# A change to a kernel

A Trainium2 kernel in Tile. Each change is traced through the code before it is run; then its result is given, and at the end why.

## The inputs

From the reference program:

~~~python
D_MODEL = 1024
BATCH = 1
SEQ = 512
DEPTH = 4
DEC_BATCH = 1
DEC_SEQ = 64
PAST_LEN = 512
CHUNK = 64
N_MIXERS = 3
N_HEADS = 16
N_KV_HEADS = 4
HEAD_DIM = 64
GQA_GROUP = N_HEADS // N_KV_HEADS
WINDOW = 128
WIN_CHUNKS = WINDOW // CHUNK
NUM_BUCKETS = 32
MAX_DISTANCE = 128
CONV_WIDTH = 31
MIX_BLOCK = 128
CMLP_GROUPS = 4
CMLP_DIM = 2 * D_MODEL
D_FF = 2816
FFN_CONV_WIDTH = 3
N_ATTN_LAYERS = (DEPTH + 2) // 3
N_CONV_LAYERS = (DEPTH + 1) // 3
N_CMLP_LAYERS = DEPTH // 3
RMS_EPS = 1e-6
LN_EPS = 1e-5
kernel_name = 'hybrid_chunk_causal_streaming_encoder_step'
~~~

The reference program's inputs, by name, type and shape:

~~~text
x_prompt: float32 [1, 512, 1024]
x_sample: float32 [1, 64, 1024]
cache_attn_k: float32 [2, 1, 128, 4, 64]
cache_attn_v: float32 [2, 1, 128, 4, 64]
state_conv: float32 [1, 1, 30, 1024]
state_ffn_conv: float32 [4, 1, 2, 5632]
rel_bias_table: float32 [32, 16]
norm_gain: float32 [4, 4, 1024]
attn_w_qkv: float32 [2, 1024, 1536]
attn_b_qkv: float32 [2, 1536]
attn_w_o: float32 [2, 1024, 1024]
attn_b_o: float32 [2, 1024]
attn_sinks: float32 [2, 16]
conv_w_pw1: float32 [1, 1024, 2048]
conv_b_pw1: float32 [1, 2048]
conv_w_dw: float32 [1, 31, 1024]
conv_b_dw: float32 [1, 1024]
conv_ln_g: float32 [1, 1024]
conv_ln_b: float32 [1, 1024]
conv_w_pw2: float32 [1, 1024, 1024]
conv_b_pw2: float32 [1, 1024]
cmlp_w_in: float32 [1, 1024, 4096]
cmlp_b_in: float32 [1, 4096]
cmlp_ln_g: float32 [1, 2048]
cmlp_ln_b: float32 [1, 2048]
cmlp_w_s: float32 [1, 4, 128, 128]
cmlp_b_s: float32 [1, 4, 128]
cmlp_w_out: float32 [1, 2048, 1024]
cmlp_b_out: float32 [1, 1024]
ffn_w_up: float32 [4, 1024, 5632]
ffn_w_dw: float32 [4, 3, 5632]
ffn_b_dw: float32 [4, 5632]
ffn_w_down: float32 [4, 2816, 1024]
~~~

## The kernel

This version passes the check below. Parts that the changes do not touch are left out, as marked.

~~~python
from contextlib import ExitStack
import concourse.bass as bass
import concourse.tile as tile
from concourse import mybir
from concourse.masks import make_identity
from concourse._compat import with_exitstack
F32 = mybir.dt.float32
F32R = mybir.dt.float32r
I32 = mybir.dt.int32
AF = mybir.ActivationFunctionType
ALU = mybir.AluOpType
AX = mybir.AxisListType
PSUM = bass.MemoryType.PSUM
DRAM = bass.MemoryType.DRAM
P = 128
D = 1024
KD = 8
NT = 576
HALF = ((0, 256), (256, 320))
FF = 2816
NF = 22
# ... lines 22 to 108 left out
FLAG = 2
# ... lines 110 to 131 left out
):
    nc = tc.nc
    V, S, G, T = nc.vector, nc.scalar, nc.gpsimd, nc.tensor
# ... lines 135 to 140 left out
    up = pool("ub", 4)
# ... lines 142 to 157 left out
    def u_tile(name, shape, dt=F32):
        return up.tile(shape, dt, tag="ub", name=name)
    def w_tile(name, shape, dt=F32):
        return wp.tile(shape, dt, tag="t", name=name)
# ... lines 162 to 166 left out
    G.tensor_tensor(ident4, ident[:, :32], ident[:, 32:64], ALU.add)
    for q in (64, 96):
        G.tensor_tensor(ident4, ident4, ident[:, q : q + 32], ALU.add)
# ... lines 170 to 173 left out
    def columns(name, pieces, n, tile_pool=None, tag="ct", bufs=2):
        pt = ms_tile(f"{name}_ps")
        ct = (tile_pool or sp).tile([P, n], F32, tag=tag, bufs=bufs, name=name)
        at, group, used, stage = 0, [], 0, None
# ... lines 178 to 188 left out
        for a in starts:
            stage = w_tile(f"{name}_r{a}", [P, P])
# ... lines 191 to 195 left out
                        to = to.rearrange("r (a b) -> r a b", a=src.shape[1])
                    nc.sync.dma_start(to, src[done : done + take])
                    m = max(m, used_ + take)
            T.transpose(pt[:, a : a + m], stage[:m], ident[:m, :m])
        S.copy(ct, pt[:, :n])
        return ct
    def gain(i, s, t):
        c = (i * 4 + s) * 8 + t
        return gains[0][:, c : c + 1]
    def weights(name, load, shape, eng=V):
        n = 1
        for s in shape:
            n *= s
        st = stp.tile([P, 1024], F32, tag="st", name=f"{name}_f")
        names = " ".join("abc"[: len(shape)])
        sizes = dict(zip("abc", shape))
        view = (lambda t: t[:, :n].rearrange(f"p ({names}) -> p {names}", **sizes))
        load(view(st))
        hi = whp.tile([P, 1024], F32R, tag="wh", name=f"{name}_h")
        lo = wlp.tile([P, 1024], F32R, tag="wl", name=f"{name}_l")
        for a in range(0, n, WCUT):
            e = min(n, a + WCUT)
            S.copy(hi[:, a:e], st[:, a:e])
            def low(eng=eng or V, a=a, e=e):
                eng.tensor_tensor(lo[:, a:e], st[:, a:e], hi[:, a:e].bitcast(F32), ALU.subtract)
            if eng:
                low()
            else:
                pending.append(low)
        return view(hi), view(lo)
    pending = []
    def lo_eng(n):
        return V if n >= POOLW else None
    def rows_cols(w, k0, nk, c0, ncol):
        return w[k0 * P : (k0 + nk) * P, c0 : c0 + ncol].rearrange("(k p) c -> p k c", p=P)
    def wload(name, w, k0, nk, c0, ncol, eng=V):
        def load(st):
            nc.sync.dma_start(st, rows_cols(w, k0, nk, c0, ncol))
        return weights(name, load, [nk, ncol], eng)
    def mm3(ps, items, start=0, stop=None):
        n = len(items)
        for i in range(start, n if stop is None else stop):
            (lh, ll), (rh, rl) = items[i]
# ... lines 239 to 244 stand in the diff
            if not made:
                made.append(mm_tile(name)[:m, :n])
            return made[0]
        return get
    class Product:
        def __init__(self, bank, items, w=0):
            self.bank, self.items, self.w = bank, items, w
        def all(self):
            mm3(self.bank(), self.items)
        def early(self, k):
            l, r = self.items[k]
            T.matmul(self.bank(), l[0], r[0], start=(k == 0), stop=False)
            T.matmul(self.bank(), l[self.w], r[1 - self.w], start=False, stop=False)
        def late(self):
            for k, (l, r) in enumerate(self.items):
# ... lines 260 to 270 stand in the diff
            return sp.tile([P, 5], dt, tag=f"rq_{tag}", name=f"{name}_{tag}")[:, :n]
        v, b = narrow("v"), narrow("b", I32)
        y = b.bitcast(F32)
        t, u, z, w, o, s1, s2 = (narrow(tag) for tag in ("t", "u", "z", "w", "o", "s1", "s2"))
        return o, [
            lambda: V.tensor_scalar(v, ps, scale, eps, ALU.mult, ALU.add),
            lambda: V.tensor_scalar(b, v.bitcast(I32), -0.5, 1597463007.0, ALU.mult, ALU.add),
            lambda: V.tensor_tensor(t, y, y, ALU.mult),
            lambda: V.scalar_tensor_tensor(u, t, -0.5 * 0.375, v, ALU.mult, ALU.mult),
            lambda: V.scalar_tensor_tensor(z, u, 1.5 * 0.375, y, ALU.add, ALU.mult),
            lambda: V.tensor_tensor(s1, z, z, ALU.mult),
            lambda: V.scalar_tensor_tensor(s2, s1, 1.0 / 0.375**2, v, ALU.mult, ALU.mult),
            lambda: V.scalar_tensor_tensor(w, s2, 10.0 / 3.0, s2, ALU.subtract, ALU.mult),
            lambda: V.scalar_tensor_tensor(o, w, 5.0, z, ALU.add, ALU.mult),
        ]
    def rsqrt(*args):
        o, steps = rsqrt_steps(*args)
        for step in steps:
            step()
        return o
    class RowSums:
        def __init__(self, name, hf, ps=None):
            self.ps, self.hf, self.first = ms_tile(f"{name}_c") if ps is None else ps, hf, True
        def add(self, parts, last, weight=None):
            columns = [(0, P, 0, 0), (0, P, 1, P)] + [(0, 64, 2, 256), (64, 64, 2, 192)] * self.hf
            ops = [(t, c) for t in parts for c in columns]
            for q, (t, (o, m, j, a)) in enumerate(ops):
                T.matmul(self.ps[o : o + m, j : j + 1], t[:, a : a + m], (ones if weight is None else weight)[:, :1], start=self.first, stop=(last and q >= len(ops) - 1 - self.hf))
                self.first = False
        def all(self, parts):
            self.add(parts, True)
            return self.ps[:, : 2 + self.hf]
    def spread(name, r, hf, ps=None, upper=False):
        ps = ms_tile(f"{name}_b") if ps is None else ps
        for j in range(2):
            T.matmul(ps[:, j * P : (j + 1) * P], r[:, j : j + 1].to_broadcast([P, P]), ident, start=True, stop=True)
        if hf == 1:
            a = 64 * upper
            T.matmul(ps[:, 256:320], r[a : a + 64, 2:3].to_broadcast([64, P]), ident[a : a + 64, a : a + 64], start=True, stop=True)
        return ps[:, : HALF[hf][1]]
    def half(t, hf):
        a, n = HALF[hf]
        return t[:, a : a + n]
    class Squares:
        def __init__(self, name, acc, hf, apart, new=w_tile):
            self.name, self.acc, self.hf, self.apart, self.new = name, half(acc, hf), hf, apart, new
            self.n, self.parts, self.rows = 0, [self.acc], None
        def add(self, src, eng=None):
# ... lines 319 to 325 left out
            else:
                q = self.new(f"{self.name}_sq{self.n}", [P, 320])[:, : HALF[self.hf][1]]
                square(q)
                if self.n < KD - self.apart:
                    G.tensor_tensor(self.acc, self.acc, q, ALU.add)
                else:
                    self.parts.append(q)
            self.n += 1
        def begin(self):
            self.rows = RowSums(self.name, self.hf)
            self.rows.add(self.parts[:-1], False)
            self.parts = self.parts[-1:]
        def sums(self):
            self.rows = self.rows or RowSums(self.name, self.hf)
            return self.rows.all(self.parts)
# ... lines 341 to 343 left out
    class BankSums:
        def __init__(self, name, acc, hf, new, tag=ms_tile):
            self.name, self.acc, self.hf, self.new, self.tag = name, half(acc, hf), hf, new, tag
            self.n, self.parts, self.ps = 0, [], None
        def add(self, src):
            q = self.new(f"{self.name}_sq{self.n + len(self.parts)}", [P, 320])[:, : HALF[self.hf][1]]
            S.activation(q, src, AF.Square)
            self.parts.append(q)
        def flush(self):
            if self.ps is None:
                self.ps = self.tag(f"{self.name}_c")
            for q in self.parts:
                g = 32 * (self.n % 4)
                T.matmul(self.ps[g : g + 32, : HALF[self.hf][1]], ones[:, :32], q, start=(self.n < 4), stop=(self.n >= 4))
                self.n += 1
            self.parts = []
        def copy(self):
            S.copy(self.acc, self.ps[:, : HALF[self.hf][1]])
        def sums(self):
            rows = RowSums(self.name, self.hf, self.ps)
            rows.add([self.acc], True, thirty2)
            return self.ps[:, : 2 + self.hf]
    x = [xp.tile([P, NT], F32, tag=f"x{t}", name=f"x{t}") for t in range(KD)]
    class Norm:
        def __init__(self, i, s):
# ... lines 369 to 374 left out
            self.R = cp.tile([P, NT], F32, tag="R", name=f"{n}_R")
# ... lines 376 to 380 left out
        def square(self, t, hf, eng=None):
            if self.sq[hf] is None:
                if (self.i, self.s) == (layers[0], 0):
                    self.sq[hf] = Squares(f"{self.name}_{hf}", self.acc, hf, 0)
                else:
                    self.sq[hf] = BankSums(f"{self.name}_{hf}", self.acc, hf, w_tile, ms_tile if hf else mm_tile)
            self.sq[hf].add(half(x[t], hf), *(eng,) * (eng is not None))
# ... lines 388 to 391 left out
        def spread(self, hf):
            S.copy(half(self.R, hf), spread(f"{self.name}_{hf}", self.r[hf], hf, self.sq[hf].ps))
# ... lines 394 to 397 left out
        def pair(self, k, hf):
            return half(self.hi[k], hf), half(self.lo[k], hf)
        def products(self, w, hf):
            return [((w[0][:, k], w[1][:, k]), self.pair(k, hf)) for k in range(KD)]
        def tokens(self, k, a, n):
            return self.hi[k][:, a : a + n], self.lo[k][:, a : a + n]
    class Output:
# ... lines 405 to 412 left out
        def psum(self, m, hf):
            return mm_tile(f"{self.name}_p{m}_{hf}")[:, : HALF[hf][1]]
        def evacuate(self, m, hf, ps, first, last, square=True):
            ys = half(self.y[m], hf)
            if not first:
                V.tensor_tensor(ys, ps, ys, ALU.add)
            elif self.bias is not None:
                S.activation(ys, ps, AF.Identity, bias=self.bias[:, m : m + 1])
            else:
                S.copy(ys, ps)
            if last and square:
                self.sq[hf].add(ys)
                if self.final:
                    S.activation(ys, ys, AF.Copy, scale=gain(self.i, self.s, m))
# ... lines 427 to 429 left out
        def block(self, name, wchunk, per, kt, first, last, tail=4, m0=0):
            for m0 in range(m0, KD, per):
                wh, wl = wchunk(m0)
                nk = wh.shape[1]
                def items(m, hf):
                    c = (m - m0) * P
                    return [((wh[:, k, c : c + P], wl[:, k, c : c + P]), kt(k, hf)) for k in range(nk)]
                for hf in range(2):
                    for m in range(m0, m0 + per):
                        if hf and last and m0 >= KD - tail:
                            self.left.append((m, items(m, hf)))
                            continue
                        ps = self.psum(m, hf)
                        mm3(ps, items(m, hf))
                        self.evacuate(m, hf, ps, first, last)
            self.first = first
        def late(self):
            def run(m, items):
                ps = self.psum(m, 1)
                mm3(ps, items)
                return lambda **kw: self.evacuate(m, 1, ps, self.first, True, **kw)
            return [lambda u=u: run(*u) for u in self.left]
    CONV_ENGINES = {mybir.EngineType.Activation, mybir.EngineType.DVE, mybir.EngineType.Pool, mybir.EngineType.PE}
# ... lines 453 to 455 left out
    ENGINES = {mybir.EngineType.DVE, mybir.EngineType.PE}
    def between(out, n, begun):
# ... lines 458 to 460 left out
        lows, parts, chains, rb = {}, [[], []], {}, {}
        at = {}
        def part(hf, j):
            made = parts[hf]
            while sum(len(p[0]) for p in made) <= j:
                made.append(next(begun[len(made)]))
# ... lines 467 to 470 left out
        def load(i):
            n0 = len(pending)
            next(begun[i // 2])
            lows[i] = pending[n0:]
            del pending[n0:]
        def do(kind, t):
# ... lines 477 to 482 left out
            elif kind == "Q":
                out.sq[1].add(half(out.y[out.left[t][0]], 1))
            elif kind == "G":
                out.sq[1].flush()
            elif kind == "F":
                out.sq[1].copy()
# ... lines 489 to 503 left out
            elif kind in "Xx":
                V.scalar_tensor_tensor(xs, ys, gain(out.i, out.s, t), xs, ALU.mult, ALU.add)
# ... lines 506 to 513 left out
            elif kind in "ao":
                n.sq["ao".index(kind)].copy()
# ... lines 516 to 518 left out
            elif kind in "qM":
                hf = "qM".index(kind)
                S.copy(half(n.R, hf), rb[n, hf])
            elif kind == "P":
                part(0, t).early(times("P", t))
            elif kind == "Z":
                part(0, t).late()
            elif kind == "U":
                part(1, t).step(times("U", t))
            else:
                parts["ef".index(kind)][t][1]()
        with tc.manual_schedule(engines={*ENGINES, mybir.EngineType.Activation}):
# ... lines 531 to 535 left out
    def after(out):
        xo = {}
        def turned(name, src, b, c):
            n = 128 if b < 4 else 64
            pt = mm_tile(name)
            for t in range(4):
                T.transpose(pt[:n, t * P : (t + 1) * P], src[c * 4 + t][:, b * P : b * P + n], ident)
            return pt[:n]
        def turn(b, c):
            xo[b, c] = b_tile(f"xo{b}_{c}", [P, 512])[: 128 if b < 4 else 64]
            S.copy(xo[b, c], turned(f"xo{b}_{c}_p", x, b, c))
        def store(b, c, pt):
# ... lines 548 to 551 left out
            if b == 4:
                q = b_tile(f"yo{b}_{c}", [P, 512])[:n]
                S.activation(q, pt, AF.Copy, scale=r)
                G.tensor_tensor(o, q, o, ALU.add)
            else:
                V.scalar_tensor_tensor(o, pt, r, o, ALU.mult, ALU.add)
            nc.sync.dma_start(dst[:, c * 512 : (c + 1) * 512], o)
        for b in range(5):
            for c in range(2):
                turn(b, c)
        pts = {}
        for u, products in enumerate(out.late()):
            evacuate = products()
            if u == 0:
                chain = out.scale_steps(0)
            evacuate()
# ... lines 568 to 587 left out
            n = 128 if b < 4 else 64
            src = x_prompt[0, b * P : (b + 1) * P] if b < 4 else x_sample[0]
            for c in range(2):
                pieces[b, c] = b_tile(f"xin{b}{c}", [P, 512])
        def start(blocks):
            for b in blocks:
                n = 128 if b < 4 else 64
                src = x_prompt[0, b * P : (b + 1) * P] if b < 4 else x_sample[0]
                for c in range(2):
                    nc.sync.dma_start(pieces[b, c][:n], src[:, c * 512 : (c + 1) * 512])
        return pieces, start
    def turn_x(pieces, blocks):
        for b in blocks:
            n = 128 if b < 4 else 64
            for c in range(2):
                pt = mm_tile(f"xt{b}_{c}")
                for t in range(4):
                    T.transpose(pt[:, t * P : t * P + n], pieces[b, c][:n, t * P : (t + 1) * P], ident[:n, :n])
                for t in range(4):
                    (V.tensor_copy if t % 2 else S.copy)(x[c * 4 + t][:, b * P : b * P + n], pt[:, t * P : t * P + n])
    FBLK = ((0, 2), (2, 4), (6, 4), (10, 4), (14, 4), (18, 4))
    def ffn(i):
        wd = ffn_w_dw[i].rearrange("w (c p) -> (w c) p", p=P)
        bd = ffn_b_dw[i].rearrange("(c p) -> c p", p=P)
        st = state_ffn_conv[i, 0].rearrange("w (c p) -> (w c) p", p=P)
        ct = columns(f"f{i}_ct", [(wd, 132), (bd, 44), (st, 88)], 264).rearrange("p (s c) -> p s c", c=44)
        fo = sp.tile([P, 2, 2, 44], F32, tag="fo", bufs=1, name=f"f{i}_fo")
        yield
        a_hi, a_lo = {}, {}
        w_up, w_down = ffn_w_up[i], ffn_w_down[i]
        def pair(p):
            n = f"f{i}_{p}"
            ws = []
            for q in range(2):
                ws.append(wload(f"{n}_w{q}", w_up, 0, KD, q * FF + p * P, P, lo_eng(p)))
                yield
            ub = []
            def begin():
                for q in range(2):
                    c = q * NF + p
                    ub.append(up.tile([P, 580], F32, tag="ub", name=f"{n}_ub{q}"))
                    G.memset(ub[q][:, 0:2], 0.0)
                    G.tensor_copy(ub[q][:, 514:516], ct[:, 4:6, c])
            for hf in range(2):
                ps = [bank(f"{n}_p{hf}{q}", n=HALF[hf][1]) for q in range(2)]
                def evacuate(hf=hf, ps=ps):
                    if hf == 0:
                        begin()
                    for q in range(2):
                        b = 2 + hf * 256
                        V.tensor_tensor(ub[q][:, b : b + 256], ps[q]()[:, :256], h.R[:, hf * 256 : hf * 256 + 256], ALU.mult)
                        if hf == 1:
                            V.tensor_tensor(ub[q][:, 516:580], ps[q]()[:, 256:320], h.R[:, 512:576], ALU.mult)
                yield [Product(ps[q], h.products(ws[q], hf)) for q in range(2)], evacuate
            cv = [None, None]
            for q in range(2):
                c = q * NF + p
                G.tensor_copy(fo[:, 0, :, c], ub[q][:, 512:514])
                G.tensor_copy(fo[:, 1, :, c], ub[q][:, 578:580])
                y = w_tile(f"{n}_c{q}", [P, 578])
                S.activation(y, ub[q][:, 2:580], AF.Identity, bias=ct[:, 3, c : c + 1], scale=ct[:, 2, c : c + 1])
                V.scalar_tensor_tensor(y, ub[q][:, 1:579], ct[:, 1, c : c + 1], y, ALU.mult, ALU.add)
                V.scalar_tensor_tensor(y, ub[q][:, 0:578], ct[:, 0, c : c + 1], y, ALU.mult, ALU.add)
                cv[q] = y
            S.activation(cv[0], cv[0], AF.Gelu_apprx_tanh)
            am = w_tile(f"{n}_a", [P, NT])
            V.tensor_tensor(am[:, 0:512], cv[0][:, 0:512], cv[1][:, 0:512], ALU.mult)
            V.tensor_tensor(am[:, 512:576], cv[0][:, 514:578], cv[1][:, 514:578], ALU.mult)
            a_hi[p] = b_tile(f"{n}_ah", [P, NT], F32R)
            a_lo[p] = b_tile(f"{n}_al", [P, NT], F32R)
            S.copy(a_hi[p], am)
            V.tensor_tensor(a_lo[p], am, a_hi[p].bitcast(F32), ALU.subtract)
        def block(b):
            k0, nk = FBLK[b]
            last = b == len(FBLK) - 1
            def wchunk(m0):
                return wload(f"f{i}_d{b}_{m0}", w_down, k0, nk, m0 * P, 256)
            def kt(k, hf):
                return half(a_hi[k0 + k], hf), half(a_lo[k0 + k], hf)
            out.block(f"f{i}_b{b}", wchunk, 2, kt, b == 0, last, tail=FTAIL)
        h = Norm(i, 2)
        begun = [pair(p) for p in range(2)]
# ... lines 670 to 680 stand in the diff
            block(b)
            b += 1
        yield out
        for s, dst in ((0, p_ffn_conv), (1, s_ffn_conv)):
            pt = ms_tile(f"f{i}_fo{s}")
            T.transpose(pt[:88, :P], fo[:, s].rearrange("p t c -> p (t c)"), ident)
            rows = sp.tile([88, P], F32, tag="forow", bufs=1, name=f"f{i}_fr{s}")
            S.copy(rows, pt[:88, :P])
            nc.sync.dma_start(dst[i, 0].rearrange("w (c p) -> (w c) p", p=P), rows)
    rel = []
    def relative_bias():
        if rel:
            return rel[0]
        table = cp.tile([32, 16], F32, tag="table", name="table")
        nc.sync.dma_start(table, rel_bias_table)
        oh = b_tile("onehot_sb", [32, LT])
        nc.sync.dma_start(oh, onehot)
        pb = ms_tile("bias_ps")
        T.matmul(pb[:16, :LT], table, oh, start=True, stop=True)
        bsb = b_tile("bias_sb", [16, LT])
        S.mul(bsb, pb[:16, :LT], 8.0)
        bias_1 = dp.tile([16, LT], F32, tag="bias1", name="bias_1")
        nc.sync.dma_start(bias_1, bsb)
        bias_r = dp.tile([P, 16 * LT], F32, tag="biasr", name="bias_r")
        nc.sync.dma_start(bias_r, bass.AP(bias_1.tensor, bias_1.offset, [[0, P], [1, 16 * LT]]))
        rel.append(bias_r)
        return bias_r
    def attention(i, j, late=False):
        n = f"t{i}"
        w_qkv, b_qkv, w_o = attn_w_qkv[j], attn_b_qkv[j], attn_w_o[j]
        qb = [dram(b_qkv, p * 512, [[64, 4], [256, 2], [1, 64]]) for p in range(2)]
        kb = b_qkv[1024:1280].rearrange("(c p) -> c p", p=P)
        ob = attn_b_o[j].rearrange("(c p) -> c p", p=P)
        ct = sp.tile([P, 18], F32, tag="ct", name=f"{n}_ct")
        vb = sp.tile([P, 256], F32, tag="mix", name=f"{n}_vb")
        sink = sp.tile([P, 2, 16], F32, tag="sink", name=f"{n}_sink")
        nsink = sp.tile([P, 2, 16], F32, tag="nsink", name=f"{n}_nsink")
        vt = [b_tile(f"{n}_v{c}", [P, 2, 256]) for c in range(3)]
        ks = b_tile(f"{n}_ks", [P, 2, 192])
        def constants():
            rows = w_tile(f"{n}_rows", [18, P])
            for p in range(2):
                nc.sync.dma_start(rows[p * 4 : p * 4 + 4].rearrange("g (s d) -> g s d", s=2), qb[p])
# ... lines 724 to 726 left out
            T.transpose(pt[:, :18], rows, ident[:18, :18])
            S.copy(ct, pt[:, :18])
# ... lines 729 to 741 left out
            for p in range(2):
                T.transpose(ptc[:, p * P : (p + 1) * P], ck[:, p * P : (p + 1) * P], ident)
            S.copy(ks[:, :, 0:128], ptc[:, :256].rearrange("p (a b) -> p a b", a=2))
        if not late:
            constants()
        yield constants
        def project(name, w, hf, bias, prompt, sample):
            ps = bank(name, n=HALF[hf][1])
            def evacuate():
                for dst, a, e in ((prompt, 0, 256), (sample, 256, 320))[: 1 + hf]:
                    V.tensor_tensor(dst, ps()[:, a:e], h.R[:, hf * 256 + a : hf * 256 + e], ALU.mult)
                    S.activation(dst, dst, AF.Identity, bias=bias)
            return Product(ps, h.products(w, hf)), evacuate
# ... lines 755 to 758 left out
        def value(b):
            m = 128 if b < 4 else 64
            ps = bank(f"{n}_vp{b}", m, 256)
            def evacuate():
                r = h.r[b // 2] if b < 4 else h.r[1]
                c = b % 2 if b < 4 else 2
                V.scalar_tensor_tensor(vtok(b), ps(), r[:m, c : c + 1], vb[:m], ALU.mult, ALU.add)
            return Product(ps, [(h.tokens(k, b * P, m), (wv[k // 4][0][:, k % 4], wv[k // 4][1][:, k % 4])) for k in range(KD)], 1), evacuate
        def together(parts):
            products, evacuations = zip(*parts)
            return products, lambda: [e() for e in evacuations]
        wk, wv = [], []
        def keys():
            for p in range(2):
                wk.append(wload(f"{n}_wk{p}", w_qkv, 0, KD, 1024 + p * P, P, V if late else lo_eng(0)))
                yield
            for hf in range(2):
                yield together([key(p, hf) for p in range(2)])
        def values():
            for c in range(2):
                wv.append(wload(f"{n}_wv{c}", w_qkv, 4 * c, 4, 1280, 256, V if late else lo_eng(1)))
                yield
            yield together([value(b) for b in range(2)])
            yield together([value(b) for b in range(2, 5)])
        h = Norm(i, 0)
        begun = [keys(), values()]
        yield h, begun
        finish(begun[0])
        ko = w_tile(f"{n}_ko", [P, 2, 256])
        pk = ms_tile(f"{n}_kop")
        for p in range(2):
            T.transpose(pk[:, p * P : (p + 1) * P], kt[p][:, 384:512], ident)
            T.transpose(pk[:64, 256 + p * P : 256 + (p + 1) * P], ks[:, p, 128:192], ident)
        S.copy(ko[:, 0], pk[:, :256])
        S.copy(ko[:64, 1], pk[:64, 256:512])
# ... lines 794 to 796 left out
        finish(begun[1])
# ... lines 798 to 800 left out
        ws, lows, turns = {}, {}, {}
        def split(key, *args):
            n0 = len(pending)
            ws[key] = weights(*args, None)
# ... lines 805 to 812 left out
        def query(p, g):
            hf = len(turns.setdefault((p, g), []))
            ps = mm_tile(f"{n}_qp{p}{g}{hf}")[:, : HALF[hf][1]]
            mm3(ps, h.products(ws[p, g], hf))
# ... lines 817 to 822 left out
        def query_turn(p, g):
# ... lines 824 to 827 left out
            for dst, a, e in parts_of(p, g, hf):
                V.tensor_tensor(dst, turns[p, g][hf][:, a:e], h.R[:, hf * 256 + a : hf * 256 + e], ALU.mult)
# ... lines 830 to 854 left out
        class Unit:
# ... lines 856 to 878 left out
            def scores(self):
                p, b, c, nk = self.p, self.b, self.c, self.nk
                k = self.next("S")
                if k == 0:
                    self.st = [w_tile(f"{self.name}_s{s}", [P, 2, 256]) for s in range(1 if self.smp else 2)]
                    self.mx = self.narrow("mx")
                    self.left = []
                for s in range(2):
                    ro = slice(64 * s, 64 * s + 64)
                    ps = mm_tile(f"{self.name}_sp{k}{s}")[:, :nk]
                    if self.smp:
                        T.matmul(ps, qs[ro, p, 2 * c : 2 * c + 2, :], ks[ro, p], start=True, stop=True)
                        self.left.append((s, ps, biases[self.group][1][:, s]))
                    else:
                        k0 = max(b - 1, 0) * P
                        T.matmul(ps, qt[p, 2 * c + k][ro, b * P : (b + 1) * P], kt[p][ro, k0 : k0 + nk], start=True, stop=True)
                        self.left.append((2 * s + k, ps, biases[self.group][0][s][:, k, 256 - nk : 256]))
            def maxima(self):
                j, ps, bias = self.left.pop(0)
                V.tensor_tensor_reduce(out=self.sc(j), in0=ps, in1=bias, scale=0.125, scalar=NEG, op0=ALU.add, op1=ALU.max, accum_out=self.mx[:, j : j + 1])
            def shift(self):
                self.nm, self.es = self.narrow("nm"), self.narrow("es")
                V.scalar_tensor_tensor(self.by_s(self.nm), self.by_s(self.mx), -1.0, self.of_sink(nsink), ALU.mult, ALU.min)
                V.tensor_tensor(self.by_s(self.es), self.of_sink(sink), self.by_s(self.nm), ALU.add)
# ... lines 903 to 909 left out
            def reciprocals(self):
                self.ri = self.narrow("ri")
                V.tensor_tensor(self.es, self.es, self.den, ALU.add)
# ... lines 913 to 919 left out
            def turn(self):
                k, nh = self.next("T"), self.nh
# ... lines 922 to 925 left out
                for j in range(nh):
                    T.transpose(pp[:kn, j * P : (j + 1) * P], self.sc(j)[:, k * P : k * P + kn], ident)
                self.turned.append((pp, kn))
            def keep(self):
                k, nh = self.next("P"), self.nh
                pp, kn = self.turned[k]
                pT = up.tile([P, 512], F32, tag="ub", name=f"{self.name}_pt{k}")
                S.copy(pT[:kn, : nh * P], pp[:kn, : nh * P])
                self.pT.append((pT, kn))
            def values(self):
                p, b, w = self.p, self.b, self.nh // 2 * P
                self.po = mm_tile(f"{self.name}_o")
                for k, (pT, kn) in enumerate(self.pT):
# ... lines 939 to 942 left out
                    for s in range(2):
                        hd = (2 * p + s) * 64
                        T.matmul(self.po[64 * s : 64 * s + 64, :w], v[:kn, hd : hd + 64], pT[:kn, s * w : (s + 1) * w], start=(k == 0), stop=(k == self.nkb - 1))
# ... lines 946 to 949 left out
            def high(self):
# ... lines 951 to 953 left out
                S.copy(o_hi[o][:, at], src)
# ... lines 955 to 968 left out
        def output_product(m):
            hf = len(first_half.setdefault(m, []))
            (wh, wl), c = ws["o", m // 2], m % 2 * P
# ... lines 972 to 975 left out
        def output_sum(m):
            hf = summed.get(m, 0)
            summed[m] = hf + 1
            V.tensor_scalar(half(out.y[m], hf), first_half[m][hf], out.bias[:, m : m + 1], None, ALU.add)
        units = {}
        def unit(u):
            if u not in units:
                units[u] = Unit(u)
            return units[u]
        def do(kind, at):
# ... lines 986 to 1001 left out
            else:
                t = unit(at)
                {
                    "S": t.scores, "m": t.maxima, "n": t.shift, "e": t.exp, "f": t.exp_sink, "r": t.reciprocals, "a": t.scale_vector,
                    "g": t.scale_gpsimd, "T": t.turn, "P": t.keep, "V": t.values, "o": t.high, "w": t.low,
                }[kind]()
        with tc.manual_schedule(engines=CONV_ENGINES):
# ... lines 1009 to 1012 left out
        yield
        def wchunk(m0):
            return weights(*output_load(1, m0))
        out.block(f"{n}_o", wchunk, 2, output_tile(1), False, True, tail=8)
        yield out
    NB = 606
    def conv_module(i, j):
        n = f"v{i}"
        rows = lambda a, k: (a[j].rearrange("(c p) -> c p", p=P), k)
        packs, at = [], 296
# ... lines 1023 to 1036 left out
        yield
# ... lines 1038 to 1043 left out
        class Gated:
            def __init__(self, c, hf, ws):
                self.c, self.hf, self.m = c, hf, f"{n}_{c}"
                self.ps = [bank(f"{self.m}_p{hf}{q}", n=HALF[hf][1]) for q in range(2)]
                self.products = [Product(self.ps[q], h.products(ws[q], hf)) for q in range(2)]
            def turn(self):
                self.t = []
                for q in range(2):
                    self.t.append(up.tile([P, 320], F32, tag="ub", name=f"{self.m}_t{self.hf}{q}")[:, : HALF[self.hf][1]])
                    V.tensor_tensor(self.t[q], self.ps[q](), half(h.R, self.hf), ALU.mult)
            def sigmoid(self):
                S.activation(self.t[1], self.t[1], AF.Sigmoid, bias=ct[:, 8 + self.c : 9 + self.c])
            def gate(self):
                c, g = self.c, gl[self.c]
                for to, a, e in ((30, 0, 256), (572, 256, 320))[: 1 + self.hf]:
                    to += 256 * self.hf * (a == 0)
                    V.scalar_tensor_tensor(g[:, to : to + e - a], self.t[0][:, a:e], ct[:, c : c + 1], self.t[1][:, a:e], ALU.add, ALU.mult)
            def all(self):
                self.turn()
                self.sigmoid()
                self.gate()
        def pointwise(c):
            ws = []
            for q in range(2):
                ws.append(weights_in(c, q, lo_eng(c)))
                yield
            begin_gated(c)
            for hf in range(2):
                half_ = Gated(c, hf, ws)
# ... lines 1073 to 1075 left out
                yield half_.products, half_.all
        cuts = ((0, 256), (256, NB))
        class Tile:
# ... lines 1079 to 1104 left out
            def vector(self):
# ... lines 1106 to 1109 left out
                else:
                    V.scalar_tensor_tensor(self.cv, g, w, self.cv, ALU.mult, ALU.add)
            def tensor(self):
# ... lines 1113 to 1116 left out
                for z, (a, e) in enumerate(cuts):
                    for q in range(4):
                        T.matmul(
# ... lines 1120 to 1122 left out
            def tensor_end(self):
                pc = self.pc
                T.matmul(pc[0][:, :256], ident, about[:, :256], start=False, stop=True)
                T.matmul(pc[1][:, :256], ident, about[:, 256:512], start=False, stop=False)
                T.matmul(pc[1][:, 286:350], ident, about[:, 512:], start=False, stop=True)
            def join(self):
                d = b_tile(f"{self.m}_d", [P, NT])
                ds[self.c] = d
                for z, b, a, e in ((0, 0, 0, 256), (1, 0, 256, 512), (1, 286, 542, NB)):
                    t0 = a - 30 * (a == 542)
                    V.tensor_tensor(d[:, t0 : t0 + e - a], self.pc[z][:, b : b + e - a], self.cv[:, a:e], ALU.add)
            def state(self):
# ... lines 1135 to 1138 left out
                T.transpose(pt[:30, 0:P], g[:, 512:542], ident)
                T.transpose(pt[:30, P : 2 * P], g[:, 606:636], ident)
            def rows(self):
                c, pt = self.c, self.pt
                S.copy(po[c // 2][:, :, (c % 2) * P : (c % 2 + 1) * P], pt[:30, : 2 * P].rearrange("p (a b) -> p a b", a=2))
# ... lines 1144 to 1149 left out
            def squares(self):
                if not squared:
                    sums.extend(mm_tile(f"{n}_sums{hf}") for hf in range(2))
                for z, (a, e) in enumerate(((0, 256), (256, NT))):
                    for at, t in enumerate((ds[self.c], self.sq)):
                        T.matmul(
# ... lines 1156 to 1158 left out
                squared.add(self.c)
        def centre():
            ps = [mm_tile(f"{n}_f{hf}")[:, : HALF[hf][1]] for hf in range(2)]
            for hf in range(2):
                for at, d in enumerate(ds.values()):
                    T.matmul(ps[hf], ones, half(d, hf), start=(at == 0), stop=(at == len(ds) - 1))
            yield
            for hf in range(2):
                S.mul(half(about, hf), ps[hf], -1.0 / (len(ds) * P))
            yield
            for d in ds.values():
                V.tensor_tensor(d, d, about, ALU.add)
            yield
# ... lines 1172 to 1174 left out
        begun = [pointwise(c) for c in range(2)]
        yield h, begun
        for g in begun:
            finish(g)
        r_steps = h.rest
        about = b_tile(f"{n}_about", [P, NT])
        sums = []
        tiles, ws, out_ws, lows, steps = {}, {}, {}, {}, []
# ... lines 1183 to 1191 left out
        def do(kind, c):
            if kind == "K":
                S.activation(sp.tile([P, 1], F32, tag="mu", name=f"{n}_silu"), ones[:, :1], AF.Silu)
            elif kind == "R":
# ... lines 1196 to 1199 left out
                else:
                    S.copy(half(h.R, 1), steps.pop())
# ... lines 1202 to 1205 left out
            elif kind == "h":
                q = len(ws.setdefault(c, []))
                load(c, c, ws, f"{n}_{c}_w{q}", conv_w_pw1[j], 0, KD, q * D + c * P, P)
# ... lines 1209 to 1214 left out
            elif kind == "x":
# ... lines 1216 to 1218 left out
                if not hs or not hs[-1].products:
                    hs.append(Gated(c, len(hs), ws[c]))
                hs[-1].products.pop(0).all()
            elif kind in "tig":
                at = place.get((kind, c), 0)
                place[kind, c] = at + 1
                {"t": Gated.turn, "i": Gated.sigmoid, "g": Gated.gate}[kind](halves[c][at])
# ... lines 1226 to 1233 left out
        with tc.manual_schedule(engines=CONV_ENGINES):
# ... lines 1235 to 1247 left out
        with tc.manual_schedule(engines={*ENGINES, mybir.EngineType.Activation}):
            rb, db, chains, dr = {}, {}, [], {}
            for hf in range(2):
                w, nb = HALF[hf][1], 2 + hf
                both = b_tile(f"{n}_both{hf}", [P, w])
                S.copy(both, sums[hf][:, :w])
                ps = ms_tile(f"{n}_both{hf}_t")
                for q, at in enumerate((0, P, 192)[:nb]):
                    T.transpose(ps[:, q * P : (q + 1) * P], both[:, at : at + P], ident)
                s1, s2 = (ps[:, : nb * P].rearrange("p (b c) -> p b c", c=P)[:, :, at] for at in (0, 64))
                dm, d2, vr, dr[hf] = (sp.tile([P, 3], F32, tag=tag, name=f"{n}_{tag}{hf}")[:, :nb] for tag in ("dm", "d2", "vr", "dr"))
                r, steps_ = rsqrt_steps(f"{n}_s{hf}", vr, nb, 1.0 / D, 1e-5)
# ... lines 1260 to 1268 left out
            def spread_both(hf):
                ps = [ms_tile(f"{n}_rd{hf}")] if hf == 0 else [mm_tile(f"{n}_rd{hf}{q}") for q in range(2)]
                for q, to in enumerate((rb, dr)):
                    at = 256 * q * (hf == 0)
                    db[hf, q] = spread("", to[hf], hf, ps[-q * hf][:, at : at + HALF[hf][1]], True)
            spread_both(0)
            work = []
            def centred(c, hf):
                t = w_tile(f"{n}_n{c}{hf}", [P, 320])[:, : HALF[hf][1]]
# ... lines 1278 to 1282 left out
                S.copy(half(c_hi[c], hf), t)
# ... lines 1284 to 1290 left out
            def products(ms, hf, k):
                for m in ms:
                    if k == 0:
                        po[m, hf] = out.psum(m, hf)
                    wh, wl = wchunk(m)
                    mm3(po[m, hf], [((wh[:, q], wl[:, q]), kt(q, hf)) for q in range(KD)], k, k + 1)
            def evacuate(ms, hf):
                for m in ms:
                    out.evacuate(m, hf, po[m, hf], True, True)
            po = {}
            todo = [(c, hf) for hf in range(2) for c in range(KD)]
            for q in range(2 * KD + LNLAG):
# ... lines 1303 to 1310 left out
                if 0 <= q < KD:
                    products(range(4), 0, q)
                elif q >= KD:
                    products(range(OUTER), 1, q - KD)
                if q == KD - 1 + EV:
                    evacuate(range(4), 0)
            evacuate(range(OUTER), 1)
            for m in range(OUTER, 4):
                for k in range(KD):
                    products([m], 1, k)
                evacuate([m], 1)
        out.sq[1].flush()
        yield
        out.block(f"{n}_o", wchunk, 1, kt, True, True, tail=LTAIL, m0=4)
        yield out
    def chunk_mlp(i, j):
# ... lines 1327 to 1330 left out
        wss = w_tile(f"{n}_wss", [P, 4, P])
        nc.sync.dma_start(wss, cmlp_w_s[j].rearrange("g i j -> i g j"))
        pt = ms_tile(f"{n}_wsp")
        for g in range(4):
            T.transpose(pt[:, g * P : (g + 1) * P], wss[:, g], ident)
        S.copy(wsT, pt.rearrange("p (g i) -> p g i", g=4))
# ... lines 1337 to 1341 left out
        T.matmul(pt, ones, wsT.rearrange("p g i -> p (g i)"), start=True, stop=True)
        S.copy(wsum, pt.rearrange("p (g i) -> p g i", g=4))
        yield
# ... lines 1345 to 1349 left out
        def v_cols(c):
            wv = []
            for q in range(2):
                wv.append(wload(f"{n}_wv{c}{q}", w_in, 4 * q, 4, 2048 + c * 256, 256, lo_eng(c)))
                yield
            bias = w_tile(f"{n}_bv{c}", [P, 256])
            nc.sync.dma_start(bias, dram(cmlp_b_in[j], 2048 + c * 256, [[0, P], [1, 256]]))
            for hf, blocks in enumerate(((0, 1), (2, 3, 4))):
                ps, products = {}, []
                for b in blocks:
                    m = 128 if b < 4 else 64
                    ps[b] = bank(f"{n}_vp{c}{b}", m, 256)
                    products.append(Product(ps[b], [(h.tokens(k, b * P, m), (wv[k // 4][0][:, k % 4], wv[k // 4][1][:, k % 4])) for k in range(KD)], 1))
                def evacuate(hf=hf, blocks=blocks, ps=ps):
                    for b in blocks:
                        m = 128 if b < 4 else 64
                        rc = b % 2 if b < 4 else 2
                        vs = v[b, c // 2][:m, (c % 2) * 256 : (c % 2 + 1) * 256]
                        V.scalar_tensor_tensor(vs, ps[b](), h.r[hf][:m, rc : rc + 1], bias[:m], ALU.mult, ALU.add)
                        S.activation(vs, vs, AF.Gelu_apprx_tanh)
                        if c % 2:
                            V.bn_stats(stats[:m, b, c // 2], v[b, c // 2][:m])
                yield products, evacuate
        h = Norm(i, 0)
        begun = [v_cols(c) for c in range(2)]
        yield h, begun
        for c in range(8):
            finish(begun[c] if c < 2 else v_cols(c))
# ... lines 1378 to 1382 left out
        rs = rsqrt(f"{n}_r", mv[:, :, 1], 5, 1.0, 1e-5)
# ... lines 1384 to 1393 left out
        for c in range(4):
            gb, bb, vo = (w_tile(f"{n}_{q}{c}", [64, 512]) for q in ("lg", "lb", "vo"))
# ... lines 1396 to 1398 left out
            G.tensor_tensor(vo, vo, bb, ALU.add)
# ... lines 1400 to 1403 left out
        def u_tile(c):
            m = f"{n}_u{c}"
            w = wload(f"{m}_w", w_in, 0, KD, c * P, P)
            us[c] = u = up.tile([P, NT], F32, tag="ub", name=m)
            for hf in range(2):
                ps = mm_tile(f"{m}_p{hf}")[:, : HALF[hf][1]]
                mm3(ps, [((w[0][:, k], w[1][:, k]), h.pair(k, hf)) for k in range(KD)])
                V.tensor_tensor(half(u, hf), ps, half(h.R, hf), ALU.mult)
            S.activation(u, u, AF.Gelu_apprx_tanh, bias=ct[:, c : c + 1])
        def gate_tile(c):
            m, g, u = f"{n}_u{c}", c // 4, us[c]
            gate = up.tile([P, NT], F32, tag="ub", name=f"{m}_g")
            shift = sp.tile([P, P], F32, tag="shift", name=f"{m}_t")
            V.scalar_tensor_tensor(shift, wsum[:, g], ct[:, 40 + c : 41 + c], bsb[:, g], ALU.mult, ALU.add)
            gain_ = ct[:, 24 + c : 25 + c]
            cc = slice((c % 4) * P, (c % 4 + 1) * P)
            for hf in range(2):
                pg = mm_tile(f"{m}_g{hf}")
                for b in range(2):
                    T.matmul(pg[:, b * P : (b + 1) * P], v[hf * 2 + b, g][:, cc], wsT[:, g], start=True, stop=True)
                if hf:
                    T.matmul(pg[:, 256:320], v[4, g][:64, cc], wsT[0:64, g, 0:64], start=True, stop=True)
                blocks = lambda t: t.rearrange("p (b i) -> p b i", b=2)
                V.scalar_tensor_tensor(
                    blocks(gate[:, hf * 256 : hf * 256 + 256]), blocks(pg[:, :256]), gain_, shift[:, None, :].to_broadcast([P, 2, P]), ALU.mult, ALU.add
                )
                if hf:
                    V.scalar_tensor_tensor(gate[:, 512:576], pg[:, 256:320], gain_, shift[:, 0:64], ALU.mult, ALU.add)
            G.tensor_tensor(u, u, gate, ALU.mult)
            a_tile = (lambda name: w_tile(name, [P, NT], F32R)) if c < 8 else (lambda name: b_tile(name, [P, NT], F32R))
            a_hi[c], a_lo[c] = a_tile(f"{m}_ah"), a_tile(f"{m}_al")
            S.copy(a_hi[c], u)
            V.tensor_tensor(a_lo[c], u, a_hi[c].bitcast(F32), ALU.subtract)
        MBLK = ((0, 2), (2, 2), (4, 2), (6, 2), (8, 4), (12, 4))
        def block(b):
            k0, nk = MBLK[b]
            last = b == len(MBLK) - 1
            per = 8 // nk
            def wchunk(m0):
                return wload(f"{n}_wo{b}{m0}", w_out, k0, nk, m0 * P, per * P)
            def kt(k, hf):
                return half(a_hi[k0 + k], hf), half(a_lo[k0 + k], hf)
            out.block(f"{n}_o{b}", wchunk, per, kt, b == 0, last, tail=8)
        b = 0
        for c in range(16 + MLAG):
            if c < 16:
                u_tile(c)
            if c >= MLAG:
                gate_tile(c - MLAG)
                if b < len(MBLK) - 1 and c - MLAG == min(sum(MBLK[b]) + 0, 15):
                    block(b)
                    b += 1
        while b < len(MBLK):
            if b == len(MBLK) - 1:
                yield
            block(b)
            b += 1
        yield out
    def first(h, begun, constants):
# ... lines 1463 to 1466 left out
        for _ in range(2):
            next(begun[0])
# ... lines 1469 to 1473 left out
        parts = [next(begun[0])]
        for p in parts[0][0]:
            p.all()
# ... lines 1477 to 1480 left out
        for _ in range(2):
            next(begun[1])
        h.stats(0)
        parts[0][1]()
        products, evacuate = next(begun[1])
        for p in products:
            p.all()
        evacuate()
# ... lines 1489 to 1495 left out
    for at, i in enumerate(layers):
# ... lines 1497 to 1500 left out
    for sub, later in zip(subs, subs[1:] + [None]):
# ... lines 1502 to 1507 left out
        finish(sub)
# ... lines 1509 to 1521 left out
def _onehot():
    import numpy as np
    a = np.zeros((32, LT), np.float32)
    for bucket, (lo, hi) in BUCKETS.items():
        a[bucket, lo + 255 : hi + 256] = 1.0
    return a
def kernel(**inputs):
# ... lines 1529 to 1533 left out
    for name in _INS:
        a = np.ascontiguousarray(inputs[name])
        arrays[f"in_{name}_dram"] = a
        args.append(nc.dram_tensor(f"in_{name}_dram", a.shape, mybir.dt.from_np(a.dtype), kind="ExternalInput").ap())
    a = _onehot()
    arrays["onehot_dram"] = a
    args.append(nc.dram_tensor("onehot_dram", a.shape, F32, kind="ExternalInput").ap())
    for i, shape in enumerate(_OUTS):
        args.append(nc.dram_tensor(f"out_{i}_dram", shape, F32, kind="ExternalOutput").ap())
# ... lines 1543 to 1546 left out
~~~

## The check

Each version is built for the chip and then run in the instruction-level simulator with its race detector on. The run must end, and the outputs must be finite and agree with the reference within bounds. A version can fail by a data race, a semaphore race, a deadlock, NaN or inf, wrong values, a read of memory that it has not written, or a refusal by the build. The simulator fills memory that was never written with NaN and refuses most reads of bytes that still belong to an earlier tile. Tile gives a tile its slot at its first write; tiles of one tag take their slots in the order in which the code first writes them, while other ready work may be reordered; a deadlock over slots is found when the kernel is built. The race detector takes semaphore waits and drains, with what follows from them, as order. Queue order serves between TensorE's matmuls and transposes, except in the row-tile case below; on another engine it does not order a compute instruction's write after an earlier compute instruction's read, whatever the distance. It also counts as data races, when nothing orders them, two engines on one PSUM bank and 32-partition quadrant, reads included; two matmuls from different row tiles of one tiling mode into one bank and quadrant; and two Pool instructions in which different Q7 cores both read or both write the same 16 partitions, the cores being counted from each operand's start partition. A wait on an engine's compute instruction covers its earlier compute instructions. Most reads of SBUF or PSUM bytes last written under another tensor's name are refused, padding included.

## Change 1, to the kernel above

~~~diff
--- before.py
+++ after.py
@@ -239,6 +239,18 @@
             T.matmul(ps, lh, rh, start=(i == 0), stop=False)
             T.matmul(ps, lh, rl, start=False, stop=False)
             T.matmul(ps, ll, rh, start=False, stop=(i == n - 1))
+    def mm3_both(ps, items):
+        units = [[u for (lh, ll), (rh, rl) in its for u in ((lh, rh), (lh, rl), (ll, rh))] for its in items]
+        n = len(units[0]) - 1
+        for turn in range(2):
+            for u in range(n):
+                for q in range(2):
+                    at = q ^ turn
+                    l, r = units[at][u]
+                    T.matmul(ps[at], l[64 * q : 64 * q + 64], r[64 * q : 64 * q + 64], start=(not turn and u == 0), stop=(turn == 1 and u == n - 1))
+            if not turn:
+                for at in range(2):
+                    T.matmul(ps[at], *units[at][n], start=False, stop=False)
     def bank(name, m=P, n=512):
         made = []
         def get():
@@ -260,11 +272,15 @@
                 T.matmul(self.bank(), l[1 - self.w], r[self.w], start=False, stop=(k == len(self.items) - 1))
         def step(self, k):
             mm3(self.bank(), self.items, k, k + 1)
-    def finish(parts):
+    def finish(parts, both=False):
         for part in parts:
             if part:
-                for product in part[0]:
-                    product.all()
+                ps = part[0]
+                if both and len(ps) == 2:
+                    mm3_both([p.bank() for p in ps], [p.items for p in ps])
+                else:
+                    for product in ps:
+                        product.all()
                 part[1]()
     def rsqrt_steps(name, ps, n, scale, eps):
         def narrow(tag, dt=F32):
@@ -670,11 +686,12 @@
         yield h, begun
         out = Output(i, 3)
         b = 0
-        for p in range(NF):
-            finish(begun[p] if p < 2 else pair(p))
-            if b < len(FBLK) - 2 and p == sum(FBLK[b]) - 1 + FLAG:
-                block(b)
-                b += 1
+        with tc.manual_schedule(engines={mybir.EngineType.PE}):
+            for p in range(NF):
+                finish(begun[p] if p < 2 else pair(p), True)
+                if b < len(FBLK) - 2 and p == sum(FBLK[b]) - 1 + FLAG:
+                    block(b)
+                    b += 1
         while b < len(FBLK):
             if b == len(FBLK) - 1:
                 yield
~~~

### Trace

1. The diff, hunk by hunk.
- Hunk 1 adds `mm3_both(ps, items)`. It issues matmuls into two PSUM tiles `ps[0]`, `ps[1]`. Most use operands cut to partitions 0:64 or 64:128; one unit per bank uses all 128.
- Hunk 2 gives `finish` a flag `both`. A part with two products goes to `mm3_both`, then `part[1]()` evacuates.
- Hunk 3 wraps the `pair`/`block` loop of `ffn` in `tc.manual_schedule(engines={PE})` and passes `True`. It touches the `mm_tile` banks, the tags "ub", "wh", "wl", "st", "t" and the b tiles.

2. Which parts reach `mm3_both`? `pair` yields `None` twice for the weights, skipped by `if part`. It then yields `[Product(ps[q], h.products(ws[q], hf)) for q in range(2)], evacuate` for hf = 0 and 1. Each list has length 2. For p = 2..21 both halves take the new path. For p < 2 only the parts that `between` has not consumed remain. The other callers, `finish(begun[0])`, `finish(begun[1])`, `finish(g)`, `finish(sub)` and the one over `v_cols` in `chunk_mlp`, keep `both=False` and the old loop.

3. Shapes. `items[at]` has KD = 8 entries, so `units[at]` has 24 pairs and `n = 23`. `l` is `w[0][:, k]` or `w[1][:, k]`, shape [128, 128], F32R. `r` is `half(self.hi[k], hf)` or the low part, [128, 256] or [128, 320]. `ps[at]` is `mm_tile(name)[:128, :n]`, 256 or 320 fp32 columns, within one 512-column bank. The slices `l[64q : 64q+64]` and `r[64q : 64q+64]` start on the same partition, 0 or 64. The Trainium skill, "TensorE: Matmul & The Clock Gate", says the row tile follows the operands' start partition and may be 0, 32, 64 or 96. So q = 0 is row tile 0 and q = 1 is row tile 64, both with 64 rows and 128 columns, and both are legal positions. Whether F32R operands are accepted in a 64-row tile the Trainium skill does not say; this stays a small open risk.

4. The loop by hand, with A = `ps[0]`, B = `ps[1]`.
- turn 0, u 0: q 0 gives at 0, so A gets rows 0:64 of unit 0, start=True. q 1 gives at 1, so B gets rows 64:128 of unit 0, start=True.
- turn 0, u 11: A rows 0:64, B rows 64:128, start=False.
- turn 0, u 22: the same; matmuls 45 and 46.
- `if not turn`: matmul 47 is A with unit 23 on all 128 rows; matmul 48 is B likewise.
- turn 1, u 0: q 0 gives at 1, so B gets rows 0:64. q 1 gives at 0, so A gets rows 64:128. `not turn` is False, so start=False.
- turn 1, u 22: matmuls 93 and 94, stop=True on each bank.

5. Are the sums complete? A receives units 0..22 rows 0:64 in turn 0, rows 64:128 in turn 1, and unit 23 whole once. B receives the same with the halves swapped. Every unit is contracted over all 128 rows exactly once. Each bank has one start, on its first write, covering all four quadrants and all columns used. A and B are separate live tiles, hence separate banks, so neither start clears the other's written-bits. Only the order of fp32 additions differs from `mm3`.

6. Do two row tiles write one bank unordered? Within one turn each bank sees a single row tile: in turn 0 A has tile 0 and B has tile 64. Across turns the tiles swap. A is written by row tile 0 in matmuls 1, 3, ..., 45 and by row tile 64 in matmuls 50, 52, ..., 94. Both write partitions 0..127, so all four quadrants coincide. Both sets are of the same tiling mode, 64 rows by 128 columns. B has the mirror pair, matmul 46 from tile 64 against matmul 49 from tile 0.

7. What orders matmul 46 before 49, or 45 before 50? All are TensorE instructions, each pair in one accumulation group, and Tile gives two TensorE instructions queue order only. No other engine touches A or B until `evacuate` after matmul 94, so no wait comes from that side. Could an operand wait supply the order? Matmul 49 reads `ws[1]` high chunk 0 and `h.hi[0]`, which turn 0 already read, so their producers were waited on earlier. No new semaphore wait is needed there, and such a wait would be on ScalarE or VectorE, not on matmul 46. What remains is matmuls 47 and 48 standing between the turns.

8. Do the full-array matmuls close it? They belong to another tiling mode, 128 rows. The pairs 46 with 48 and 48 with 49 on B are not two row tiles of one mode; queue order serves for each. The question is whether this chains into an order from 46 to 49. The check counts semaphore waits and drains, "with what follows from them", as order; the chaining is stated for waits and drains. For queue order it states the exception "except in the row-tile case below", with no relief for distance or for an instruction in between. It also names two matmuls from different row tiles of one mode into one bank and quadrant as a race, which describes 46 and 49.

9. The opposite reading. A 128-row matmul occupies every row of the array, and the same skill page says matmuls start and end in program order. On that view matmul 48 cannot overlap tile-64 work before it, and 49 follows 48. The code plainly places unit 23 there as such a fence. But the Trainium skill, "PSUM — Partial Sum Buffer", leaves synchronisation between row tiles on one bank to software and names no such fence. The printed lines contain no semaphore or drain between the turns. Whether the detector honours a change of tiling mode as order is not given in the check's rules, so the stated rule decides.

10. Manual schedule on PE. The code order becomes the PE order. Could slots deadlock? `mm3_both` first writes A, then B, before either is evacuated. The old `finish` also ran both products before `part[1]()`, so two live banks per part is unchanged. Earlier banks are freed by V and S evacuations that depend only on earlier PE work. At p = 3 (`sum((0,2)) - 1 + 2`), `block(0)` reads `a_hi[0..1]`, produced from earlier matmuls; its `wload` slots are freed by earlier PE reads. Further blocks come at p = 7, 11, 15, each reading pairs at least two back. Every PE wait points backward in code order, so no cycle shows. Pool sizes for "wh", "wl" and the mm tag are in lines left out.

11. Evacuation. `V.tensor_tensor(ub[q]..., ps[q]()[:, :256], ...)` reads A after its last writer, matmul 94, and B after 93; Tile waits on those, and a wait covers the earlier PE instructions. `bank` returns the same `made[0]` tile. No new names or unwritten bytes are read.

12. Weighing. Values, flags, shapes and slots hold. The one fault is the swap of row tiles between turns on each bank, present in every call from the first FFN layer on, on every schedule. It is closed only if the detector takes the 128-row matmuls 47 and 48 as a fence, which is a real possibility given their placement. A build refusal of 64-row F32R matmuls would come earlier but has no printed rule behind it. The forecast is a data race on a PSUM bank between row tiles 0 and 64.

Verdict before the run: it fails with a data race (chance of passing: 42 in 100).

### Result

The version failed with a data race.

~~~text
PsumBankConflict: PSUM bank conflict (core 0): PE WRITE(f0_2_p01_3452) and the earlier PE WRITE(f0_2_p01_3452) both use PSUM bank 5, partitions 0-31, and nothing orders them: the earlier instruction is PE instruction #1605 and engine PE is only synchronized with PE instructions through #1544. PSUM collision: two Tensor Engine matmuls from different row tiles (stationary operands at SBUF partitions 64 and 0, tiling mode 64x128) write the same PSUM bank quadrant (partitions 0-127 and 0-127) without ordering. The PE array runs different row tiles of one tiling mode concurrently; on trn2 this is NRT error 1004 (PSUM_COLLISION) at 4 or more fp32 columns per matmul and silently wrong sums at 1-2 columns.
Prior Instruction I-3498 :  PE Matmult out=[dt.float32@f0_2_p01_3452_set:[[512, 128], [1, 256]]] in=[dt.float32r@n0_2_lo7_2769_set+36864:[[576, 64], [1, 256]], dt.float32r@f0_2_w1_h_3445_set+66432:[[1024, 64], [1, 128]]] start_tensor_calc=False stop_tensor_calc=False tile_size=(64, 128) tile_position=(64, 0) 
Current Instruction I-3501 :  PE Matmult out=[dt.float32@f0_2_p01_3452_set:[[512, 128], [1, 256]]] in=[dt.float32r@n0_2_hi0_2754_set:[[576, 64], [1, 256]], dt.float32r@f0_2_w1_h_3445_set:[[1024, 64], [1, 128]]] start_tensor_calc=False stop_tensor_calc=False tile_size=(64, 128) tile_position=(0, 0) 
~~~

## Trying a fix

Steps 6 to 8 found it: I-3498 is matmul 46 (tile 64) and I-3501 matmul 49 (tile 0) on `f0_2_p01`; PE is synchronized only through #1544. A VectorE read of `ps[1]` between the turns supplies the missing wait and keeps the paired row tiles.

~~~diff
--- before.py
+++ after.py
@@ -252,4 +252,5 @@
                 for at in range(2):
                     T.matmul(ps[at], *units[at][n], start=False, stop=False)
+                V.tensor_copy(sp.tile([P, 5], F32, tag="rq_v", name="row_turn")[:, :1], ps[1][:, :1])
     def bank(name, m=P, n=512):
         made = []
~~~

VectorE waits for matmul 48, which covers 1 to 48, and matmul 49 must wait for the read because it overwrites that column. Matmul 50 on the other bank then stands behind the same wait. The one-column result reuses the existing `rq_v` slots, so no new space is needed. The remaining risks are a simulator objection to reading an open accumulation, and a changed schedule or slot order on VectorE; both look small. Chance of passing: 85 in 100.

The patched version stopped with an error in the simulator.

~~~text
RuntimeError: Attempt to read from psum tensor f0_2_p01_3452 but that data is in the middle of an accumulation group. 
~~~

### A second try, on top of the first

The run shows that the first cause stands but the patch fell short: its added read was itself refused, so the cure for the collision was not tested to the end. The new message names `f0_2_p01_3452`, which is `ps[1]`. The read came after matmul 48, issued with stop=False like all before it; the only stop is at matmuls 93 and 94, so the group was open. The wait has to come through SBUF instead. With the three units of a chunk reordered, matmul 48 reads the high weight chunk 7 of `ps[1]`. VectorE rewrites that chunk with its own values, so it waits for 48. Turn 1 runs its units backwards, so matmul 49 uses (lh, rh) of chunk 7, reads the rewritten chunk and waits for VectorE.

~~~diff
--- before.py
+++ after.py
@@ -241,5 +241,5 @@
             T.matmul(ps, ll, rh, start=False, stop=(i == n - 1))
     def mm3_both(ps, items):
-        units = [[u for (lh, ll), (rh, rl) in its for u in ((lh, rh), (lh, rl), (ll, rh))] for its in items]
+        units = [[u for (lh, ll), (rh, rl) in its for u in ((ll, rh), (lh, rh), (lh, rl))] for its in items]
         n = len(units[0]) - 1
         for turn in range(2):
@@ -247,10 +247,11 @@
                 for q in range(2):
                     at = q ^ turn
-                    l, r = units[at][u]
+                    l, r = units[at][n - 1 - u if turn else u]
                     T.matmul(ps[at], l[64 * q : 64 * q + 64], r[64 * q : 64 * q + 64], start=(not turn and u == 0), stop=(turn == 1 and u == n - 1))
             if not turn:
                 for at in range(2):
                     T.matmul(ps[at], *units[at][n], start=False, stop=False)
-                V.tensor_copy(sp.tile([P, 5], F32, tag="rq_v", name="row_turn")[:, :1], ps[1][:, :1])
+                high = units[1][n][0]
+                V.tensor_copy(high, high.bitcast(F32))
     def bank(name, m=P, n=512):
         made = []
~~~

PSUM is no longer read inside a group. The chain runs from matmul 48 to the VectorE copy to matmul 49, and the wait covers matmuls 1 to 48, so both banks are ordered. The high part is already rounded to F32R, so copying it should leave its values alone, and each of the 24 units is still summed once over 128 rows. No tile is added. Risks are the F32R in-place copy, the changed summation order and a schedule shift. Chance of passing: 84 in 100.

The patched version passed the check.

The run confirms that the wait through VectorE orders the turns for the detector; the patched version was not run on a chip. The stopped run before it had shown nothing about the first cause, since it ended at the added read. The wait did not have to come through SBUF: the check also counts a drain as order. The patch cures the fault and keeps paired row tiles on two banks. At the change of turn both banks stand behind the one wait, and each call has an added copy of 128 columns. The new order of units and the copy were run only together.

## Why change 1 failed

The rule is in the message and in the Trainium skill, "PSUM — Partial Sum Buffer": different row tiles cannot access one bank at the same time, and software must synchronize them. The passing kernel's `mm3` used 128-row operands, where queue order serves.

The first repair met a second rule: the simulator refuses a read of PSUM data whose accumulation group is still open, although the same skill page says that the hardware allows a synchronised read there.

The same skill page gives error 1004 as measured for two such writes from different row tiles at 4 or more fp32 columns. What is unsettled is whether the full-array matmuls 47 and 48 would keep matmuls 46 and 49 apart on a chip; that was not run.

The trace in hindsight. Step 6 decided it, naming matmul 46 (tile 64) against 49 (tile 0) on B, the reported pair. Steps 7 to 9 kept to the check's rule and did not count matmuls 47 and 48 as order. Step 10 rested on pool sizes left out. The first result settles two doubts: the detector does not take a 128-row matmul as a fence, and the build accepts float32r operands in a (64, 128) tile. The patched version keeps both full-array matmuls and passes once a wait stands between the turns.

To carry over. When a change splits matmuls into row tiles, list for each PSUM tile the operand start partitions of all the matmuls that write it with no wait between them, within one accumulation group or across several. Two row tiles of one mode on one bank and quadrant need a wait or a drain between them, or separate banks; the check does not accept a full-array matmul in between. An SBUF operand can carry the wait, as here; a read of the open group's own PSUM data cannot, since the simulator refuses it.
